# A change to a kernel

A Trainium2 kernel in raw Bass. Each change is traced through the code before it is run; then its result is given, and at the end why.

## The inputs

From the reference program:

~~~python
D_MODEL = 1024
BATCH = 1
SEQ = 256
DEPTH = 2
N_MIXERS = 2
D_FF = 2816
HG_HEADS = 8
HG_KEY = D_MODEL // HG_HEADS
HG_VAL = D_MODEL // HG_HEADS
HG_CHUNK = 64
FOX_HEADS = 16
FOX_HEAD_DIM = D_MODEL // FOX_HEADS
Q_BLOCK = 128
N_HG_LAYERS = (DEPTH + 1) // 2
N_FOX_LAYERS = DEPTH // 2
EPS = 1e-6
MASK_VALUE = -1e30
MIN_GATE = 1e-30
N_MEM = 256
N_MIXERS_2 = 3
HEAD_DIM = 64
MIX_HEADS = 12
MIX_WIDTH = MIX_HEADS * HEAD_DIM
XA_HEADS = 4
XA_WIDTH = XA_HEADS * HEAD_DIM
OUT_IN = MIX_WIDTH + XA_WIDTH
ROPE_THETA = 500000.0
ROT_DIM = HEAD_DIM // 4
LN_EPS = 1e-5
RMS_EPS = 1e-6
DEEPNORM_ALPHA = (2.0 * DEPTH) ** 0.25
DEEPNORM_BETA = (8.0 * DEPTH) ** -0.25
NSA_KV_HEADS = 4
NSA_GROUP = MIX_HEADS // NSA_KV_HEADS
NSA_KV_WIDTH = NSA_KV_HEADS * HEAD_DIM
CMP_LEN = 32
CMP_STRIDE = 16
CMP_HIDDEN = 128
SEL_BLOCK = 64
SEL_TOPK = 16
WINDOW = 512
NSA_QBLOCK = 32
NSA_IN = MIX_WIDTH + 6 * NSA_KV_WIDTH + 3 * MIX_HEADS + XA_WIDTH
MLA_Q_RANK = 256
MLA_KV_RANK = 128
def setup_inputs(seed=0):
    out = dict(first_inputs(seed))
    for name, value in second_inputs(seed + 1).items():
        if name != "x":
            out[name + "_2"] = value
    return out
def setup_inputs(seed=0):
    import zlib
    import numpy as np
    out = dict(_drawn_inputs(seed))
    spreads = {}
    factors = {'fox_q_norm_g': 6.041,
     'fox_k_norm_g': 5.54,
     'nsa_cmp_pe_2': 7.529,
     'mla_q_norm_2': 8.0,
     'mla_kv_norm_2': 8.0,
     'moe_b_grp_2': 8.0,
     'moe_b_exp_2': 8.0}
    for name, (base, spread) in spreads.items():
        noise = np.random.default_rng([zlib.crc32(name.encode()), seed]).standard_normal(out[name].shape)
        drawn = base * np.exp(spread * noise) if base else spread * noise
        out[name] = __import__('jax').numpy.asarray(drawn.astype(out[name].dtype))
    for name, factor in factors.items():
        out[name] = (out[name] * factor).astype(out[name].dtype)
    return out
~~~

## The kernel

This version passes the check below. Parts that the changes do not touch are left out, as marked.

~~~python
from contextlib import ExitStack
import numpy as np
import concourse.bass as bass
from concourse import mybir
F32 = mybir.dt.float32
F32R = mybir.dt.float32r
BF16 = mybir.dt.bfloat16
I32 = mybir.dt.int32
U32 = mybir.dt.uint32
ALU = mybir.AluOpType
ACT = mybir.ActivationFunctionType
X_AXIS = mybir.AxisListType.X
ds = bass.ds
P = 128
D = 1024
KD = D // P
T = 256
TT = T // P
FF = 2816
HG_H, HG_CHUNK = 8, 64
# ... lines 21 to 34 left out
ARENA = 17408
NSA_ROT, NSA_THETA = 16, 500000.0
MLA_THETA = 10000.0
C_IDENT, C_ONES, C_EPS, C_LNEPS = 0, 128, 256, 257
# ... lines 39 to 43 left out
C_INVN, C_INVM = C_RESET + 256, C_RESET + 257
# ... lines 45 to 51 left out
def constants():
# ... lines 53 to 56 left out
    for first, half, at in [(0, 8, C_ROTN), (64, 8, C_ROTN), (64, 16, C_ROTM)]:
# ... lines 58 to 74 left out
    for first in (0, 64):
        c[first:first + NSA_ROT, C_INVN] = np.tile(inv(NSA_THETA, NSA_ROT), 2)
# ... lines 77 to 93 left out
    def wait(self, eng, n=None):
# ... lines 95 to 108 left out
    def wait_free(self, eng, n, turns=0):
# ... lines 110 to 114 left out
        self.psum = psum
        self.ready = [ctx.enter_context(nc.semaphore(f"bank_ready_{b}")) for b in range(4)]
        self.free = [ctx.enter_context(nc.semaphore(f"bank_free_{b}")) for b in range(4)]
        self.number, self.done_at, self.own = {}, {}, [0] * 4
# ... lines 119 to 125 left out
        self.number[name], self.done_at[name] = len(self.number), (sem, value)
# ... lines 127 to 142 left out
    def wait_read(self, eng, name):
        n = self.number[name]
        eng.wait_ge(self.free[n % 4], n // 4 + 1)
R_NORM, R_LB, R_HGN, R_LNG, R_LNB, R_FQ, R_FK, R_MQ, R_MKV, N_ROWS = 0, 48, 56, 57, 89, 121, 122, 123, 125, 126
class Core:
    def __init__(self, ctx, nc, a):
# ... lines 149 to 171 left out
        with ExitStack() as split:
            split.enter_context(nc.sbuf_tensor("before_units", [P, ARENA + 4 * KD * T], F32))
# ... lines 174 to 178 left out
        self.sq = f32("squares", [P, KD, T])
# ... lines 180 to 183 left out
        self.normed = self.y[:].rearrange("p (u b t) -> p u b t", u=2, b=2)
        self.plan = f32("moe_plan", [1, 2], I32)
        self.std, self.rstd = f32("std", [P, T]), f32("rstd", [P, T])
# ... lines 187 to 191 left out
        self.zeros = f32("zeros", [P, 512], BF16)
        self.psum = ctx.enter_context(nc.psum_tensor("banks", [P, 8, 512], F32))
        self.acc = self.psum[:, 0:4, :].rearrange("p b (h t) -> p (b h) t", h=2)
        self.banks = Banks(ctx, nc, self.psum)
        s = lambda n: ctx.enter_context(nc.semaphore(n))
        self.s = s
        self.ident_ready, self.params_ready = s("ident_ready"), s("params_ready")
        self.const_ready, self.zero_ready, self.rows_ready = s("const_ready"), s("zero_ready"), s("rows_ready")
        self.x_ready = s("x_ready")
        self.x_turns = 0
        self.norm_sq, self.xn_ready, self.norm_rstd = s("norm_sq"), s("xn_ready"), s("norm_rstd")
        self.xs_hi, self.xs_lo = s("xs_hi"), s("xs_lo")
        self.norms, self.splits, self.xn_tiles, self.ffns, self.his = 0, 0, 0, 0, 0
        self.norm_sum, self.norm_std = s("norm_sum"), s("norm_std")
        self.piece_hi, self.piece_lo, self.piece_used = s("piece_hi"), s("piece_lo"), s("piece_used")
        self.n_pieces = 0
        self.gu_hi, self.gu_lo, self.out_hi, self.out_lo = s("gu_hi"), s("gu_lo"), s("out_hi"), s("out_lo")
        self.gu_ready, self.out_used, self.h_ready = s("gu_ready"), s("out_used"), s("h_ready")
        self.gu_normed = s("gu_normed")
        self.sg_ready, self.h_prod = s("sg_ready"), s("h_prod")
        self.steps = 0
# ... lines 213 to 232 left out
        self.first_gate, self.gate_hi, self.gate_lo = s("first_gate"), s("gate_hi"), s("gate_lo")
# ... lines 234 to 255 left out
    def keep_busy(self, pe, out, n, cols=512):
        for _ in range(n):
            pe.matmul(out[:, 0:cols], self.zeros[:, 0:P], self.zeros[:, 0:cols], start=True, stop=True, skip_group_check=True)
    def const(self, at, n, p=P):
        return self.c[0:p, at:at + n]
# ... lines 261 to 264 left out
    def ones(self):
        return self.const(C_ONES, P)
class Start:
# ... lines 268 to 273 left out
        self.turn = k.x_turns
# ... lines 275 to 284 left out
        for at, n, src in [
            (R_NORM, 48, a["norm_g"].rearrange("l n (k p) -> (l n k) p", p=P)),
            (R_LB, 8, a["hg_lb_logits"].rearrange("l (k p) -> (l k) p", p=P)),
            (R_HGN, 1, a["hg_out_norm_g"]),
            (R_LNG, 32, a["ln_g_2"].rearrange("l n (k p) -> (l n k) p", p=P)),
            (R_LNB, 32, a["ln_b_2"].rearrange("l n (k p) -> (l n k) p", p=P)),
# ... lines 291 to 298 left out
    def pool(self, eng):
        k = self.k
        eng.memset(k.zeros[:], 0.0).then_inc(k.zero_ready, 1)
        eng.wait_ge(k.x_ready, 4)
# ... lines 303 to 321 left out
    def dve(self, dve):
        k, b = self.k, self.k.banks
        for q in range(4):
            src = b.wait(dve, f"x{q}")
            ins = dve.tensor_copy(k.x[:, 2 * q:2 * q + 2, :].rearrange("p k t -> p (k t)"), src)
            ins.then_inc(k.x_ready, 1)
            if q == 0:
                dve.wait_ge(k.x_ready, 1)
                b.release(dve, "x0")
                src = b.wait(dve, "params")
                dve.tensor_copy(k.param[:, 0:N_ROWS], src[:, 0:N_ROWS]).then_inc(k.params_ready, 1)
                b.read(dve.tensor_copy(k.pe_cols[:], src[:, P:P + 32]), "params")
        dve.wait_ge(k.x_ready, 4)
# ... lines 335 to 337 left out
class RmsNorm:
    def __init__(self, k, row):
        self.k, self.row, self.i, self.turn, self.first = k, row, k.norms, k.x_turns, k.xn_tiles
# ... lines 341 to 343 left out
    def act_squares(self, act):
        k = self.k
        for c in range(4):
            act.wait_ge(k.x_ready, 4 * (self.turn - 1) + c + 1)
            act.activation(k.sq[:, 2 * c:2 * c + 2], k.x[:, 2 * c:2 * c + 2], ACT.Square).then_inc(k.norm_sq, 1)
    def pe(self, pe):
        k = self.k
        out = k.banks.claim(pe, f"norm{self.i}")[:, 0:T]
        for kk in range(KD):
            if kk % 2 == 0:
                pe.wait_ge(k.norm_sq, 4 * self.i + kk // 2 + 1)
            last = pe.matmul(out, k.ones, k.sq[:, kk], start=kk == 0, stop=kk == KD - 1)
        k.banks.filled(last, f"norm{self.i}")
        k.keep_busy(pe, k.psum[:, 0, :], 26)
    def act_std(self, act):
        k = self.k
        src = k.banks.wait(act, f"norm{self.i}")[:, 0:T]
        k.banks.read(act.activation(k.std[:], src, ACT.Sqrt, bias=k.const(C_EPS, 1), scale=1.0 / D), f"norm{self.i}")
    def dve(self, dve):
        k = self.k
        k.banks.wait_read(dve, f"norm{self.i}")
        dve.reciprocal(k.rstd[:], k.std[:]).then_inc(k.norm_rstd, 1)
        dve.wait_ge(k.norm_rstd, self.i + 1)
        for kk in range(KD):
            g = k.param[:, R_NORM + self.row * KD + kk:R_NORM + self.row * KD + kk + 1]
            dve.scalar_tensor_tensor(out=k.xn[:, kk], in0=k.x[:, kk], scalar=g, in1=k.rstd[:],
                                     op0=ALU.mult, op1=ALU.mult).then_inc(k.xn_ready, 1)
    def wait_xn(self, eng, tiles=KD):
# ... lines 372 to 377 stand in the diff
        k.norms += 1
        k.steps += steps
        k.splits += 1
        self.ffn, self.hi0 = k.ffns, k.his
        k.ffns += 1
# ... lines 383 to 390 stand in the diff
    def sp(self, eng):
        k, r, half = self.k, self.k.ring, self.body // 2
        turns = (self.steps // 2) // half
        def load(f, i, more):
# ... lines 395 to 402 left out
        if not self.j0:
# ... lines 404 to 406 left out
        with eng.Fori(0 if self.j0 else 1, turns) as i:
            for f in range(half):
                load(f, i, i * (half // SLOTS))
        for f in range(turns * half, self.steps // 2):
# ... lines 411 to 426 left out
    def act_first_gate(self, act):
# ... lines 428 to 430 left out
        act.wait_ge(k.gu_ready, 1)
        act.activation(self.first_tile(k.w_hi, 0), self.first_tile(None, 0), ACT.Copy).then_inc(k.gate_hi, 1)
    def act_first_rest(self, act):
        k = self.k
        k.ring.wait_full(act, self.fills[0])
        act.activation(self.first_tile(k.w_hi, 1), self.first_tile(None, 1), ACT.Copy).then_inc(k.gu_hi, 1)
        act.wait_ge(k.out_used, 1)
        raw = k.ring.slot(self.fills[0])[:, 4096:4096 + D]
        act.activation(k.w_hi[:, 0, 2048:3072], raw, ACT.Copy).then_inc(k.out_hi, 1)
    def dve_first_gate(self, dve):
        k = self.k
        dve.wait_ge(k.gate_hi, 1)
        dve.tensor_tensor(self.first_tile(k.w_lo, 0), self.first_tile(None, 0), self.first_tile(k.w_hi.bitcast(F32), 0),
                          ALU.subtract).then_inc(k.gate_lo, 1)
    def dve_first_rest(self, dve):
        k = self.k
        dve.wait_ge(k.gu_hi, 1)
        dve.tensor_tensor(self.first_tile(k.w_lo, 1), self.first_tile(None, 1), self.first_tile(k.w_hi.bitcast(F32), 1),
                          ALU.subtract).then_inc(k.gu_lo, 1)
        self.dve_split_out(dve, 0, 0)
    def act_split(self, act, j, base, more):
        k, n = self.k, self.fills[j // 2]
        b, jj, raw = j % 2, j % 2, k.ring.slot(n)
        k.ring.wait_full(act, n, more)
        act.wait_ge(k.gu_ready, base + 1)
        act.activation(k.w_hi[:, b, 0:2048].rearrange("p (k n) -> p k n", n=P),
                       raw[:, 0:4096].rearrange("p (k n) -> p k n", n=256)[:, :, jj * P:(jj + 1) * P],
                       ACT.Copy).then_inc(k.gu_hi, 1)
        act.wait_ge(k.out_used, base + 1)
        act.activation(k.w_hi[:, b, 2048:3072], raw[:, 4096 + jj * D:4096 + (jj + 1) * D],
                       ACT.Copy).then_inc(k.out_hi, 1)
    def dve_split_gu(self, dve, j, base):
        k, n = self.k, self.fills[j // 2]
        b, jj, raw = j % 2, j % 2, k.ring.slot(n)
        dve.wait_ge(k.gu_hi, base + 1)
        dve.tensor_tensor(k.w_lo[:, b, 0:2048].rearrange("p (k n) -> p k n", n=P),
                          raw[:, 0:4096].rearrange("p (k n) -> p k n", n=256)[:, :, jj * P:(jj + 1) * P],
                          k.w_hi[:, b, 0:2048].bitcast(F32).rearrange("p (k n) -> p k n", n=P),
                          ALU.subtract).then_inc(k.gu_lo, 1)
    def dve_split_out(self, dve, j, base):
        k, n = self.k, self.fills[j // 2]
        b, jj, raw = j % 2, j % 2, k.ring.slot(n)
        dve.wait_ge(k.out_hi, base + 1)
        dve.tensor_tensor(k.w_lo[:, b, 2048:3072], raw[:, 4096 + jj * D:4096 + (jj + 1) * D],
                          k.w_hi[:, b, 2048:3072].bitcast(F32), ALU.subtract).then_inc(k.out_lo, 1)
    def dve_release(self, dve, j, base):
        if j % 2 == 1:
            dve.wait_ge(self.k.out_lo, base + 1)
            dve.sem_inc(self.k.ring.free[self.fills[j // 2] % SLOTS], 1)
    def dve_normed(self, dve, j, base):
# ... lines 481 to 487 stand in the diff
        act.wait_ge(k.gu_normed, 2 * base + 1)
        act.activation(k.sg[:, b], k.normed[:, 0, b], ACT.Silu).then_inc(k.sg_ready, 1)
    def dve_hidden(self, dve, j, base):
        k, b = self.k, j % 2
        dve.wait_ge(k.sg_ready, base + 1)
        dve.wait_ge(k.gu_normed, 2 * base + 2)
        left, right = k.sg[:, b], k.normed[:, 1, b]
        dve.tensor_tensor(k.h32[:, b], left, right, ALU.mult).then_inc(k.h_prod, 1)
        dve.wait_ge(k.out_used, base + 1)
        dve.tensor_tensor(k.h_hi[:, b], left, right, ALU.mult).then_inc(k.h_prod, 1)
        dve.wait_ge(k.h_prod, 2 * base + 2)
        dve.tensor_tensor(k.h_lo[:, b], k.h32[:, b], k.h_hi[:, b].bitcast(F32), ALU.subtract).then_inc(k.h_ready, 1)
    def pool(self, pool):
        pass
    def pe_three(self, pe, out, w_hi, w_lo, m_hi, m_lo, start, stop):
# ... lines 503 to 524 stand in the diff
        pe.wait_ge(k.h_ready, base + 3)
        for n in range(KD):
            at = 2048 + n * P
            last = self.pe_three(pe, k.acc[:, n], k.w_hi[:, b, at:at + P], k.w_lo[:, b, at:at + P],
                                 k.h_hi[:, b], k.h_lo[:, b], False, True)
# ... lines 530 to 545 stand in the diff
                self.pe_gate_up(pe, (t + 1) % 2, i * 2 + (self.j0 + t + 1))
                self.pe_down(pe, t % 2, i * 2 + (self.j0 + t))
# ... lines 548 to 553 stand in the diff
    def act_input(self, act):
        k = self.k
        for c in range(4):
            tiles = slice(2 * c, 2 * c + 2)
# ... lines 558 to 568 stand in the diff
            if not self.j0 and c == 2:
                self.dve_first_gate(dve)
            for kk in (2 * c, 2 * c + 1):
                dve.wait_ge(k.xs_hi, self.hi0 + kk + 1)
                ins = dve.scalar_tensor_tensor(out=k.x_lo[:, kk], in0=k.x[:, kk], scalar=self.gain(kk),
                                               in1=k.x_hi[:, kk].bitcast(F32), op0=ALU.mult, op1=ALU.subtract)
            ins.then_inc(k.xs_lo, 1)
# ... lines 576 to 582 stand in the diff
        else:
# ... lines 584 to 625 stand in the diff
        k = self.k
        for c in range(4):
            dve.scalar_tensor_tensor(out=k.x[:, 2 * c:2 * c + 2], in0=k.acc[:, 2 * c:2 * c + 2], scalar=0.5,
                                     in1=k.x[:, 2 * c:2 * c + 2], op0=ALU.mult, op1=ALU.add).then_inc(k.x_ready, 1)
# ... lines 630 to 636 left out
class Finish:
    def __init__(self, k):
        self.k = k
        self.turn = k.x_turns
        k.banks.plan("y0", "y1", "y2", "y3")
        self.stored, self.turned = k.s("stored"), k.s("turned")
        self.y = k.arena[:, 0:TT * D].rearrange("p (t d) -> p t d", t=TT)
    def pe(self, pe):
        k, b = self.k, self.k.banks
        pe.wait_ge(k.x_ready, 4 * self.turn)
# ... lines 647 to 657 left out
    def sp(self, eng):
        k, b = self.k, self.k.banks
        for q in range(4):
            b.wait_read(eng, f"y{q}")
            eng.dma_start(k.a["out"][0, (q // 2) * P:(q // 2 + 1) * P, (q % 2) * 512:(q % 2 + 1) * 512],
                          self.y[:, q // 2, (q % 2) * 512:(q % 2 + 1) * 512]).then_inc(self.stored, 16)
# ... lines 664 to 669 stand in the diff
            some = blocks[at:at + per_fill]
            n = self.k.ring.plan(len(some))
            for i, (name, src) in enumerate(some):
                self.block_fill[name] = (n, i, src)
    def sp_blocks(self, eng, names=None):
        k, last = self.k, None
# ... lines 676 to 687 left out
        for kk in range(KD):
            last = pe.matmul(out, w(kk), moving[:, kk], start=kk == 0, stop=kk == KD - 1)
        return last
    def plan_pieces(self, fill, w, cols, per):
        k, made = self.k, []
        for kk in range(0, KD, per):
# ... lines 694 to 711 left out
        self.in_split, self.cat_split, self.hi0 = self.k.splits, self.k.splits + 1, self.k.his
# ... lines 713 to 716 left out
    def pe_wait_input(self, pe):
        pe.wait_ge(self.k.xs_lo, 4 * self.in_split + 4)
    def pe_three(self, pe, out, left, right, start, stop):
        (l_hi, l_lo), (r_hi, r_lo) = left, right
        pe.matmul(out, l_hi, r_hi, start=start, stop=False, skip_group_check=True)
        pe.matmul(out, l_hi, r_lo, start=False, stop=False, skip_group_check=True)
        return pe.matmul(out, l_lo, r_hi, start=False, stop=stop, skip_group_check=True)
    def pe_tile(self, pe, out, made, n, x, split=None):
        for i, m in enumerate(made):
# ... lines 726 to 728 left out
            for j in range(per):
                kk = i * per + j
                if split is not None and kk % 2 == 0:
                    pe.wait_ge(self.k.xs_lo, 4 * split + kk // 2 + 1)
                last = self.pe_three(pe, out, (hi[:, j], lo[:, j]), (x[0][:, kk], x[1][:, kk]), kk == 0, kk == KD - 1)
            last.then_inc(self.k.piece_used, 1)
    def pe_columns(self, pe, name, split=None):
        k = self.k
        out = k.banks.claim(pe, name)
        for made, n, to in self.jobs[name]:
            self.pe_tile(pe, out[0:n, to:to + T], made, n, (k.half[1], k.half[0]), split)
    def pe_rows(self, pe, names):
        k = self.k
        made, width = self.jobs[names[0]]
        per = KD // len(made)
        banks = [k.banks.claim(pe, name) for name in names]
# ... lines 745 to 780 left out
    def act_input(self, act, src, wait):
        k = self.k
        for c in range(4):
            wait(act, c)
            act.activation(k.half[1][:, 2 * c:2 * c + 2], src[:, 2 * c:2 * c + 2], ACT.Copy).then_inc(k.xs_hi, 1)
    def dve_input(self, dve, src):
        k = self.k
        for c in range(4):
            cs = slice(2 * c, 2 * c + 2)
            dve.wait_ge(k.xs_hi, self.hi0 + c + 1)
            dve.tensor_tensor(k.half[0][:, cs], src[:, cs], k.half[1][:, cs].bitcast(F32), ALU.subtract).then_inc(k.xs_lo, 1)
# ... lines 792 to 797 left out
    def act_cat_hi(self, act, c):
        k = self.k
        act.wait_ge(self.cat_ready, c + 1)
        act.activation(k.half[0][:, 2 * c:2 * c + 2], k.cat[:, 2 * c:2 * c + 2], ACT.Copy).then_inc(k.xs_hi, 1)
        self.act_cat = c + 1
    def dve_cat_lo(self, dve, c):
        k, cs = self.k, slice(2 * c, 2 * c + 2)
        dve.wait_ge(k.xs_hi, self.hi0 + 4 + c + 1)
        dve.tensor_tensor(k.half[1][:, cs], k.cat[:, cs], k.half[0][:, cs].bitcast(F32), ALU.subtract).then_inc(k.xs_lo, 1)
# ... lines 807 to 813 left out
        self.turn = k.x_turns
# ... lines 815 to 837 left out
    def pe_out(self, pe):
        k, b = self.k, self.k.banks
        for n, half in self.out_order:
# ... lines 841 to 846 left out
            for j in range(4):
                kk = 4 * half + j
                if n == 0 and kk % 2 == 0:
                    pe.wait_ge(k.xs_lo, 4 * self.cat_split + kk // 2 + 1)
                last = self.pe_three(pe, out, (hi[:, j], lo[:, j]), (k.half[0][:, kk], k.half[1][:, kk]), n % 2 == 0 and kk == 0, kk == KD - 1)
            last.then_inc(k.piece_used, 1)
    def dve_out(self, dve, scale=1.0):
        k = self.k
        self.dve_pieces(dve, self.in_pieces + PIECES)
        for c in range(self.dve_cat, 4):
            self.dve_cat_lo(dve, c)
# ... lines 858 to 863 stand in the diff
            for done in ([], [0], [1], [2, 3])[c]:
                dve.wait_ge(k.x_ready, 4 * self.turn + done + 1)
                k.banks.release(dve, f"{self.out_name}_o{done}")
class Hgrn2(Mixer):
    STEPS, PER_STEP = 16, 2
    def __init__(self, k, norm):
        self.k, self.norm = k, norm
        a = k.a
        w = a["hg_w_in"][0]
        cols = lambda part, n: w[:, part * D + n * 256:part * D + (n + 1) * 256]
# ... lines 874 to 888 left out
        part = lambda n: ar[:, n * 2048:(n + 1) * 2048].rearrange("p (h t) -> p h t", h=HG_H)
        self.q, self.kk, self.f, self.g = part(0), part(1), part(2), part(3)
# ... lines 891 to 893 left out
        self.decay, at = [self.f], 5 * 2048
# ... lines 895 to 914 left out
        psum = self.k.psum
# ... lines 916 to 948 left out
        for part in "zq":
# ... lines 950 to 996 left out
    def act(self, act):
# ... lines 998 to 1001 left out
        self.act_input(act, k.xn, lambda eng, c: self.norm.wait_xn(eng, 2 * c + 2))
        self.act_pieces(act, "hg_z0")
        for name in self.names:
            self.act_pieces(act, self.ahead(name))
            part, n = name[3], int(name[4])
# ... lines 1007 to 1025 left out
        b.read(act.activation(self.root, src, ACT.Sqrt, bias=k.const(C_EPS, 1, HG_H), scale=1.0 / P), "hg_n")
# ... lines 1027 to 1029 left out
    def dve_step(self, dve, i):
        k, seq = self.k, self.k.dve_seq
        level, group = i // 2 - 1, i % 2
        hs, ms = slice(4 * group, 4 * group + 4), slice(8 * group, 8 * group + 8)
        src = self.step_banks(level, group)
        dve.wait_ge(self.scored, i + 1)
        if level < 0:
            dve.tensor_tensor(self.q[:, hs], self.q[:, hs], self.f[:, hs], ALU.mult).then_inc(self.stepped, 1)
            eye = k.ident.unsqueeze(1).to_broadcast([P, 8, P])
            dve.tensor_tensor(self.score[:, ms], src, eye, ALU.mult).then_inc(self.placed, 1)
            return
        L, nb = 1 << level, P >> level
        by = self.decay[level][:, hs].rearrange("p h (b a) -> p h b a", a=2)
        if level < 6:
            flat = lambda t, a: t[:, hs].rearrange("p h t -> p (h t)").rearrange("p (b a l) -> p b a l", a=2, l=L)[:, :, a, :]
            decay = lambda a: (self.decay[level][:, hs].rearrange("p h t -> p (h t)").rearrange("p (b a) -> p b a", a=2)[:, :, a:a + 1]
                               .to_broadcast([P, 4 * nb, L]))
            keys, queries, ahead, behind = flat(self.kk, 0), flat(self.q, 1), decay(1), decay(0)
        else:
            keys, queries = self.kk[:, hs, 0:L], self.q[:, hs, T - L:T]
            ahead, behind = by[:, :, 0, 1:2].to_broadcast([P, 4, L]), by[:, :, 1, 0:1].to_broadcast([P, 4, L])
        dve.wait_ge(self.stepped, i - 1)
        dve.wait_ge(self.f_ready, 3 + 2 * level + group if level else 4)
        seq.inc(dve.tensor_tensor(keys, keys, ahead, ALU.mult))
        dve.tensor_tensor(queries, queries, behind, ALU.mult).then_inc(self.stepped, 1)
        seq.wait(dve)
        if level < 6:
            dve.tensor_tensor(self.decay[level + 1][:, hs], by[:, :, :, 0], by[:, :, :, 1], ALU.mult).then_inc(self.f_ready, 1)
        mask = k.const(C_LEVEL + level * P, P).bitcast(U32).rearrange("p (b a l) -> p b a l", a=2, l=L)[:, :, 1, :]
        to = self.score[:, ms].rearrange("p m (b a l) -> p m b a l", a=2, l=L)[:, :, :, 1, :]
        dve.wait_ge(self.placed, i - 1)
        dve.copy_predicated(to, mask.unsqueeze(1).to_broadcast([P, 8, nb // 2, L]),
                            src.rearrange("p m (b l) -> p m b l", l=L)).then_inc(self.placed, 1)
    def dve(self, dve):
# ... lines 1064 to 1089 left out
        base = self.job_end["hg_q3"]
# ... lines 1091 to 1112 left out
class Attention(Mixer):
    TURN_LAG, COPY_LAG, VALUE_LAG, DEEP = 2, 3, 3, 4
    def plan_units(self, name, units, at):
# ... lines 1116 to 1119 left out
        part = lambda t: t.rearrange("p (r h t) -> p r h t", r=2, h=2)
# ... lines 1121 to 1129 left out
    def causal_unit(self, head, queries, keys, values, scale, gate=None, first=True, bias=None):
# ... lines 1131 to 1141 left out
    def tiles(self, u):
# ... lines 1143 to 1156 left out
        last = [None, None]
        for t, at, n in self.tiles(pair[0]):
# ... lines 1159 to 1187 left out
        at = 0
# ... lines 1189 to 1273 left out
        for t, at, w in self.tiles(pair[0]):
# ... lines 1275 to 1277 left out
    def dve_quarter(self, dve, q):
        k = self.k
        dve.wait_ge(k.att_out, self.u0 + self.quarter_end[q] + 1)
        tiles = slice(2 * q, 2 * q + 2)
# ... lines 1282 to 1285 left out
class Fox(Attention):
    def __init__(self, k, norm):
        self.k, self.norm = k, norm
# ... lines 1289 to 1305 left out
        part = lambda n: ar[:, n * 2048:(n + 1) * 2048].rearrange("p (h t) -> p h t", h=8)
        self.q, self.kk, self.g = part(0), part(1), part(2)
# ... lines 1308 to 1318 left out
        self.raw_ready, self.normed, self.wz_ready = s("raw"), s("normed"), s("wz")
# ... lines 1320 to 1346 left out
        for kk in range(KD):
# ... lines 1348 to 1378 left out
    def act(self, act):
# ... lines 1380 to 1389 left out
        for name in self.names:
            self.act_pieces(act, self.ahead(name))
            part, n = name[4], int(name[5])
# ... lines 1393 to 1420 left out
    def dve(self, dve):
# ... lines 1422 to 1426 left out
        def norm(kind):
# ... lines 1428 to 1478 left out
class Rope:
# ... lines 1480 to 1482 left out
        self.k, self.turn = k, k.x_turns
        self.sined = k.s("rope_sined")
        self.angle, self.turns, self.half = (k.arena[:, n * 512:(n + 1) * 512].rearrange("p (r t) -> p r t", r=2) for n in range(3))
# ... lines 1486 to 1490 left out
        act.activation(self.half, self.angle, ACT.Sin, scale=0.5).then_inc(self.sined, 1)
    def dve(self, dve):
# ... lines 1493 to 1500 left out
        steps = [
# ... lines 1502 to 1518 left out
        self.before = k.x_turns
# ... lines 1520 to 1533 left out
        for kk in range(KD):
# ... lines 1535 to 1539 left out
        for kk in range(KD):
# ... lines 1541 to 1590 left out
        for kk in (KD - 2, KD - 1):
# ... lines 1592 to 1646 left out
        for part, to in (("mk", self.mk), ("mv", self.mv)):
# ... lines 1648 to 1650 left out
class Memory(Attention):
# ... lines 1652 to 1664 left out
    def dve_rotate(self, dve, name, raw, out, cos, sin, shape):
# ... lines 1666 to 1670 left out
        first = seq.n
# ... lines 1672 to 1699 left out
        self.first, self.then = ("kc", "vc", "ks", "kw", "vs", "vw"), ("q0", "q1", "q2", "xq", "gt")
# ... lines 1701 to 1904 left out
        after = dict(zip(("kw", "q0", "q1", "q2", "xq"), enumerate(self.rotated)))
# ... lines 1906 to 1978 left out
        self.q, self.kk, self.v = cut(0, P, MLA_H, T), cut(3072, P, MLA_H, T), cut(6144, P, TT, MLA_H * HD)
# ... lines 1980 to 1982 left out
        self.std = cut(10496, P, 2, T)
# ... lines 1984 to 2102 left out
        for out, src, row, std in ((self.cq[:, 0], cq[:, 0:T], R_MQ, 0), (self.cq[:, 1], cq[:, T:2 * T], R_MQ + 1, 0),
                                   (self.ckv, ckv[:, 0:T], R_MKV, 1)):
# ... lines 2105 to 2122 left out
class Moe:
    GROUPS, SLOTS_N, STEPS, TURN = G_N, G_N + 1, 2 * E_G, 2 * E_G + 1
    def __init__(self, k, layer, norm):
        self.k, self.layer, self.turn = k, layer, k.x_turns
        k.x_turns += 1
        norm.moe = self
# ... lines 2129 to 2140 left out
        sq, wide = flat(k.sq[:]), flat(k.wide[:, 1])
        cut = lambda at, n: sq[:, at:at + 2 * n].rearrange("p (t n) -> p t n", t=2)
        self.logits, self.group, self.chosen, self.first = cut(0, 20), cut(40, 4), cut(48, 4), cut(56, 4)
# ... lines 2144 to 2155 left out
        self.w_hi, self.w_lo = pieces(k.w_hi), pieces(k.w_lo)
        x = lambda t: flat(t[:])[:, 0:D].rearrange("p (k n) -> p k n", n=P)
        self.x_hi, self.x_lo = x(k.x_hi), x(k.x_lo)
# ... lines 2159 to 2184 left out
        at = self.GROUPS * self.TURN
# ... lines 2186 to 2216 left out
        for kk in range(KD):
# ... lines 2218 to 2228 left out
        both = self.group.rearrange("p t n -> p (t n)")
# ... lines 2230 to 2263 left out
    def pe_gather(self, pe, slot, c):
        k, b = self.k, self.k.banks
        first = isinstance(slot, int)
        at = slice(0, P) if first else ds(slot * P, P)
# ... lines 2268 to 2270 left out
        for kk in range(4 * c, 4 * c + 4):
# ... lines 2272 to 2275 left out
    def pe_three(self, pe, out, m_hi, m_lo, w_hi, w_lo, start, stop):
        pe.matmul(out, m_hi, w_hi, start=start, stop=False, skip_group_check=True)
        pe.matmul(out, m_lo, w_hi, start=False, stop=False, skip_group_check=True)
        return pe.matmul(out, m_hi, w_lo, start=False, stop=stop, skip_group_check=True)
    def pe_gate_up(self, pe, s, p, n):
        pe.wait_ge(self.sem["gu_lo"], n * 4 + (p + 1))
        kk = 4 * (s % 2) + p
        for n, out in enumerate((self.gate_bank(s // 2), self.up_bank(s // 2))):
            at = slice(n * 512, (n + 1) * 512)
            last = self.pe_three(pe, out, self.x_hi[:, kk], self.x_lo[:, kk],
                                 self.w_hi[:, p, at], self.w_lo[:, p, at], kk == 0, kk == KD - 1)
        last.then_inc(self.sem["gu_used"], 1)
# ... lines 2288 to 2307 left out
    def pe_slot(self, pe, i, count):
        k, sem = self.k, self.sem
        end = self.STEPS - 1
        for s in range(self.STEPS):
            e, turns = s // 2, s % 2 == 0
            if s < 2:
                pe.wait_ge(sem["xs_lo"], i * 2 + (2 * self.gather0 + s + 1))
# ... lines 2315 to 2329 left out
        for kk in range(KD):
# ... lines 2331 to 2333 left out
                pe.wait_ge(sem["xs_lo"], i * 2 + (2 * self.gather0 + 3))
            if kk == 6:
                pe.wait_ge(sem["xs_lo"], i * 2 + (2 * self.gather0 + 4))
# ... lines 2337 to 2398 left out
    def act_silu(self, act, i, e):
        sem, n = self.sem, self.expert(i, e)
        act.wait_ge(sem["gu_used"], self.step(i, 2 * e + 1) * 4 + 8)
        act.wait_ge(sem["hidden"], n + 2)
        act.activation(self.silu_gate, self.gate_bank(e), ACT.Silu).then_inc(sem["silu"], 1)
# ... lines 2404 to 2407 left out
    def act_slot(self, act, i, count):
        k, end = self.k, self.STEPS - 1
        act.activation(k.table[:], k.const(C_ONES, 1), ACT.Silu)
        for s in range(1, self.STEPS):
            e, turns = s // 2, s % 2 == 0
# ... lines 2413 to 2467 left out
    def dve_route(self, dve):
# ... lines 2469 to 2497 left out
        for t in range(TT):
            dve.tensor_scalar(self.place[:, t, 0:P], k.const(C_IOTA, P), self.pos[:, t, 0:1], None, ALU.is_equal).then_inc(sem["placed"], 1)
# ... lines 2500 to 2527 left out
    def dve_tokens(self, dve, gather, c):
        k, sem = self.k, self.sem
        dve.wait_ge(sem["xs_hi"], gather * 2 + (2 * self.gather0 + c + 1))
        dve.tensor_tensor(self.x_lo[:, 4 * c:4 * c + 4], k.psum[:, 2 + c, :].rearrange("p (k n) -> p k n", n=P),
                          self.x_hi[:, 4 * c:4 * c + 4].bitcast(F32), ALU.subtract).then_inc(sem["xs_lo"], 1)
    def dve_gate_up(self, dve, s, p, n):
        sem = self.sem
        dve.wait_ge(sem["gu_hi"], n * 4 + (p + 1))
        dve.tensor_tensor(self.gate_up_piece(s, p, self.w_lo), self.gate_up_piece(s, p),
                          self.gate_up_piece(s, p, self.w_hi.bitcast(F32)), ALU.subtract).then_inc(sem["gu_lo"], 1)
    def dve_down(self, dve, d, j, n):
        sem = self.sem
        dve.wait_ge(sem["dn_hi"], n * 2 + (j + 1))
        dve.tensor_tensor(self.down_piece(d, j, self.w_lo), self.down_piece(d, j),
                          self.down_piece(d, j, self.w_hi.bitcast(F32)), ALU.subtract).then_inc(sem["dn_lo"], 1)
# ... lines 2543 to 2554 left out
    def dve_slot(self, dve, i, count):
# ... lines 2556 to 2560 left out
        for s in range(1, self.STEPS):
            e, turns = s // 2, s % 2 == 0
# ... lines 2563 to 2570 left out
            else:
                dve.wait_ge(sem["gu_lo"], self.step(i, s) * 4 + 4)
# ... lines 2573 to 2580 left out
    def dve_end(self, dve, i, ahead):
# ... lines 2582 to 2600 left out
        if ahead:
            for p in (2, 3):
                self.dve_gate_up(dve, 0, p, self.step(i + 1, 0))
            dve.wait_ge(sem["gu_lo"], self.step(i + 1, 0) * 4 + 4)
# ... lines 2605 to 2622 left out
def make_stages(k, stages):
    a = k.a
    made = []
    order = [
        lambda: Ffn(k, FF // P, swiglu_sources(a, 0, 0), 0),
        lambda: Hgrn2(k, RmsNorm(k, 1)),
        lambda: Ffn(k, FF // P, swiglu_sources(a, 0, 1), 2),
        lambda: Ffn(k, FF // P, swiglu_sources(a, 1, 0), 3),
        lambda: Fox(k, RmsNorm(k, 4)),
        lambda: Ffn(k, FF // P, swiglu_sources(a, 1, 1), 5),
        lambda: Nsa(k),
        lambda: LayerNorm(k, 0),
        lambda: Moe(k, 0, made[-1]),
        lambda: LayerNorm(k, 1, MemoryRows(k, 1, "mla", (11008, 11520, 12032, 0))),
        lambda: Mla(k, made[-1].memory),
        lambda: LayerNorm(k, 2),
        lambda: Moe(k, 1, made[-1]),
        lambda: LayerNorm(k, 3),
# ... lines 2641 to 2646 stand in the diff
         'nsa_cmp_pe_2', 'nsa_cmp_w1_2', 'nsa_cmp_w2_2', 'mla_w_in_2', 'mla_q_norm_2', 'mla_w_uq_2',
         'mla_kv_norm_2', 'mla_w_ukv_2', 'mem_w_kv_2', 'w_out_2', 'ln_g_2', 'ln_b_2', 'moe_w_grp_2', 'moe_b_grp_2',
         'moe_w_exp_2', 'moe_b_exp_2', 'moe_w_gate_2', 'moe_w_up_2', 'moe_w_down_2']
def build(nc, a, stages=99):
    with ExitStack() as ctx:
        k = Core(ctx, nc, a)
        start = Start(k)
        made = make_stages(k, stages)
# ... lines 2655 to 2657 left out
        def _(sp):
            start.sp(sp)
            for stage in made:
# ... lines 2661 to 2663 left out
        def _(act):
            start.act_dma(act)
            act.wait_ge(k.ident_ready, 16)
            for stage in made:
                stage.act(act)
        @block.vector
        def _(dve):
            for sem in k.ring.free:
                dve.sem_inc(sem, 1)
            dve.sem_inc(k.gu_ready, 2)
            dve.sem_inc(k.out_used, 2)
            dve.sem_inc(k.h_ready, 2)
# ... lines 2676 to 2705 left out
~~~

## The check

Each version is built for the chip and then run in the instruction-level simulator with its race detector on. The run must end, and the outputs must be finite and agree with the reference within bounds. A version can fail by a data race, a semaphore race, a deadlock, NaN or inf, wrong values, a read of memory that it has not written, or a refusal by the build. The simulator fills memory that was never written with NaN and refuses most reads of bytes that still belong to an earlier tile.

## Change 1, to the kernel above

~~~diff
--- before.py
+++ after.py
@@ -372,6 +372,7 @@
         eng.wait_ge(self.k.xn_ready, self.first + tiles)
 class Ffn:
     PARTS = 3
+    following = None
     def __init__(self, k, steps, sources, row):
         self.k, self.steps, self.sources, self.row = k, steps, sources, row
         self.j0, self.split, self.norm, self.turn = k.steps, k.splits, k.norms, k.x_turns
@@ -383,8 +384,8 @@
         k.his += KD
         self.fills = [k.ring.plan(3) for _ in range(steps // 2)]
         self.body = 2 * SLOTS
-        self.turns = (steps - 1) // self.body
-        self.rest = steps - 1 - self.turns * self.body
+        self.turns = (steps - 2) // self.body
+        self.bank0 = len(k.banks.number)
         k.x_turns += 1
     def fill_more(self, i):
         return i * (48 * self.body // 6)
@@ -481,7 +482,7 @@
         k, b = self.k, j % 2
         dve.wait_ge(k.gu_ready, base + 3)
         for part in range(2):
-            dve.tensor_tensor(k.normed[:, part, b], k.psum[:, 4 + b, part * T:(part + 1) * T], k.rstd[:], ALU.mult).then_inc(k.gu_normed, 1)
+            dve.tensor_tensor(k.normed[:, part, b], self.ring_bank(b)[:, part * T:(part + 1) * T], k.rstd[:], ALU.mult).then_inc(k.gu_normed, 1)
     def act_silu(self, act, j, base):
         k, b = self.k, j % 2
         act.wait_ge(k.h_ready, base + 1)
@@ -503,22 +504,67 @@
         pe.matmul(out, w_hi, m_hi, start=start, stop=False, skip_group_check=True)
         pe.matmul(out, w_hi, m_lo, start=False, stop=False, skip_group_check=True)
         return pe.matmul(out, w_lo, m_hi, start=False, stop=stop, skip_group_check=True)
-    def pe_gate_up(self, pe, b, base, first=False):
-        k = self.k
-        if self.j0 or not first:
-            pe.wait_ge(k.gu_lo, base + 1)
+    def ring_bank(self, n):
+        return self.k.psum[:, 4 + (self.bank0 + n) % 4, :]
+    def pe_half(self, pe, b, part, kk):
+        k, at = self.k, (part * KD + kk) * P
+        return self.pe_three(pe, self.ring_bank(b)[:, part * T:(part + 1) * T], k.w_hi[:, b, at:at + P], k.w_lo[:, b, at:at + P],
+                             k.x_hi[:, kk], k.x_lo[:, kk], kk == 0, kk == KD - 1)
+    def pe_gate_up(self, pe, b, base):
+        k = self.k
+        pe.wait_ge(k.gu_lo, base + 1)
         pe.wait_ge(k.h_ready, base + 1)
         for part in range(2):
-            if first and not self.j0:
-                pe.wait_ge(k.gu_lo if part else k.gate_lo, 1)
             for kk in range(KD):
-                if first and part == 0 and kk % 2 == 0:
+                last = self.pe_half(pe, b, part, kk)
+        last.then_inc(k.gu_ready, 1)
+    def pe_clear(self, pe, bank):
+        k = self.k
+        pe.matmul(k.psum[:, bank, :], k.zeros[:, 0:P], k.zeros[:], start=True, stop=True, skip_group_check=True)
+    def pe_very_first(self, pe):
+        k = self.k
+        self.pe_sums(pe)
+        k.banks.wait_read(pe, "params")
+        for part in range(2):
+            pe.wait_ge(k.gu_lo if part else k.gate_lo, 1)
+            for kk in range(KD):
+                if part == 0 and kk % 2 == 0:
                     pe.wait_ge(k.xs_lo, 4 * self.split + kk // 2 + 1)
-                at = (part * KD + kk) * P
-                last = self.pe_three(pe, k.psum[:, 4 + b, part * T:(part + 1) * T],
-                                     k.w_hi[:, b, at:at + P], k.w_lo[:, b, at:at + P],
-                                     k.x_hi[:, kk], k.x_lo[:, kk], kk == 0, kk == KD - 1)
+                last = self.pe_half(pe, 0, part, kk)
         last.then_inc(k.gu_ready, 1)
+        for bank in range(4):
+            self.pe_clear(pe, bank)
+    def pe_first(self, pe):
+        k = self.k
+        out = [self.ring_bank(0)[:, part * T:(part + 1) * T] for part in range(2)]
+        tile = lambda w, part, kk: w[:, 0, (part * KD + kk) * P:(part * KD + kk + 1) * P]
+        pe.wait_ge(k.h_ready, self.j0 + 1)
+        if self.follows_ffn:
+            k.keep_busy(pe, self.ring_bank(2), 5)
+        pe.wait_ge(k.gu_lo, self.j0 + 1)
+        for kk in range(KD):
+            if kk % 2 == 0:
+                pe.wait_ge(k.x_ready, 4 * (self.turn - 1) + kk // 2 + 1)
+                self.pe_clear(pe, kk // 2)
+            pe.wait_ge(k.xs_hi, self.hi0 + kk + 1)
+            for part in range(2):
+                for w in (k.w_hi, k.w_lo):
+                    pe.matmul(out[part], tile(w, part, kk), k.x_hi[:, kk], start=kk == 0 and part == 0 and w is k.w_hi, stop=False,
+                              skip_group_check=True)
+        for kk in range(KD):
+            if kk % 2 == 0:
+                pe.wait_ge(k.xs_lo, 4 * self.split + kk // 2 + 1)
+            for part in range(2):
+                last = pe.matmul(out[part], tile(k.w_hi, part, kk), k.x_lo[:, kk], start=False, stop=kk == KD - 1, skip_group_check=True)
+        last.then_inc(k.gu_ready, 1)
+        self.pe_sums(pe)
+    def pe_sums(self, pe):
+        k, out = self.k, self.ring_bank(2)[:, 0:T]
+        for kk in range(KD):
+            if kk % 2 == 0:
+                pe.wait_ge(k.norm_sq, 4 * self.norm + kk // 2 + 1)
+            last = pe.matmul(out, k.ones, k.sq[:, kk], start=kk == 0, stop=kk == KD - 1)
+        last.then_inc(k.norm_sum, 1)
     def pe_down(self, pe, b, base):
         k = self.k
         pe.wait_ge(k.out_lo, base + 1)
@@ -530,16 +576,10 @@
         last.then_inc(k.out_used, 1)
     def pe(self, pe):
         k = self.k
-        out = k.psum[:, 0, 0:T]
-        for kk in range(KD):
-            if kk % 2 == 0:
-                pe.wait_ge(k.norm_sq, 4 * self.norm + kk // 2 + 1)
-            last = pe.matmul(out, k.ones, k.sq[:, kk], start=kk == 0, stop=kk == KD - 1)
-        last.then_inc(k.norm_sum, 1)
-        self.pe_gate_up(pe, 0, self.j0, first=True)
-        pe.wait_ge(k.norm_std, self.ffn + 1)
-        for bank in range(4):
-            pe.matmul(k.psum[:, bank, :], k.zeros[:, 0:P], k.zeros[:], start=True, stop=True, skip_group_check=True)
+        if self.j0:
+            self.pe_first(pe)
+        else:
+            self.pe_very_first(pe)
         turns, rest = divmod(self.steps - 1, 2)
         with pe.Fori(0, turns) as i:
             for t in range(2):
@@ -548,6 +588,7 @@
         for j in range(2 * turns, self.steps - 1):
             self.pe_gate_up(pe, (j + 1) % 2, self.j0 + j + 1)
             self.pe_down(pe, j % 2, self.j0 + j)
+        pe.wait_ge(k.norm_std, self.ffn + 1)
         self.pe_down(pe, (self.steps - 1) % 2, self.j0 + self.steps - 1)
     def gain(self, kk):
         return self.k.param[:, R_NORM + self.row * KD + kk:R_NORM + self.row * KD + kk + 1]
@@ -558,11 +599,17 @@
             if not self.j0 and c == 2:
                 self.act_first_gate(act)
             act.wait_ge(k.x_ready, 4 * (self.turn - 1) + c + 1)
-            act.activation(k.sq[:, tiles], k.x[:, tiles], ACT.Square).then_inc(k.norm_sq, 1)
-            if not self.j0 and c == 0:
-                act.wait_ge(k.params_ready, 1)
+            if not self.j0:
+                act.activation(k.sq[:, tiles], k.x[:, tiles], ACT.Square).then_inc(k.norm_sq, 1)
+                if c == 0:
+                    act.wait_ge(k.params_ready, 1)
             for kk in (2 * c, 2 * c + 1):
                 act.activation(k.x_hi[:, kk], k.x[:, kk], ACT.Copy, scale=self.gain(kk)).then_inc(k.xs_hi, 1)
+    def act_squares(self, act):
+        k = self.k
+        for c in range(4):
+            tiles = slice(2 * c, 2 * c + 2)
+            act.activation(k.sq[:, tiles], k.x[:, tiles], ACT.Square).then_inc(k.norm_sq, 1)
     def dve_input(self, dve):
         k = self.k
         for c in range(4):
@@ -576,7 +623,7 @@
     def act_std(self, act):
         k = self.k
         act.wait_ge(k.norm_sum, self.ffn + 1)
-        act.activation(k.std[:], k.psum[:, 0, 0:T], ACT.Sqrt, bias=k.const(C_EPS, 1), scale=1.0 / D).then_inc(k.norm_std, 1)
+        act.activation(k.std[:], self.ring_bank(2)[:, 0:T], ACT.Sqrt, bias=k.const(C_EPS, 1), scale=1.0 / D).then_inc(k.norm_std, 1)
     def act(self, act):
         if self.j0:
             self.act_split(act, 0, self.j0, 0)
@@ -584,42 +631,57 @@
             act.wait_ge(self.k.zero_ready, 1)
             act.activation(self.k.root_of_zero[:], self.k.zeros[:, 0:1], ACT.Sqrt)
         self.act_input(act)
-        if not self.j0:
+        if self.j0:
+            self.act_squares(act)
+            self.act_split(act, 1, self.j0 + 1, 0)
+            self.act_std(act)
+        else:
             self.act_first_rest(act)
-        self.act_std(act)
+            self.act_std(act)
+            self.act_split(act, 1, self.j0 + 1, 0)
         with act.Fori(0, self.turns) as i:
             for t in range(self.body):
-                self.act_split(act, t + 1, i * self.body + (self.j0 + t + 1), self.fill_more(i))
                 self.act_silu(act, t, i * self.body + (self.j0 + t))
-        for j in range(self.turns * self.body, self.steps - 1):
-            self.act_split(act, j + 1, self.j0 + j + 1, 0)
+                self.act_split(act, t + 2, i * self.body + (self.j0 + t + 2), self.fill_more(i))
+        for j in range(self.turns * self.body, self.steps - 2):
             self.act_silu(act, j, self.j0 + j)
-        self.act_silu(act, self.steps - 1, self.j0 + self.steps - 1)
+            self.act_split(act, j + 2, self.j0 + j + 2, 0)
+        for j in (self.steps - 2, self.steps - 1):
+            self.act_silu(act, j, self.j0 + j)
+    def dve_root(self, dve):
+        k = self.k
+        dve.wait_ge(k.norm_std, self.ffn + 1)
+        dve.reciprocal(k.rstd[:], k.std[:]).then_inc(k.norm_rstd, 1)
+        dve.wait_ge(k.norm_rstd, self.norm + 1)
     def dve_step(self, dve, j, base):
-        self.dve_split_gu(dve, j + 1, base + 1)
         self.dve_normed(dve, j, base)
         self.dve_split_out(dve, j + 1, base + 1)
         self.dve_hidden(dve, j, base)
         self.dve_release(dve, j + 1, base + 1)
     def dve(self, dve):
         k = self.k
+        self.dve_input(dve)
         if self.j0:
-            self.dve_split_gu(dve, 0, self.j0)
             self.dve_split_out(dve, 0, self.j0)
-        self.dve_input(dve)
-        if not self.j0:
+            self.dve_split_gu(dve, 1, self.j0 + 1)
+            self.dve_root(dve)
+        else:
             self.dve_first_rest(dve)
-        dve.wait_ge(k.norm_std, self.ffn + 1)
-        dve.reciprocal(k.rstd[:], k.std[:]).then_inc(k.norm_rstd, 1)
-        dve.wait_ge(k.norm_rstd, self.norm + 1)
+            self.dve_root(dve)
+            self.dve_split_gu(dve, 1, self.j0 + 1)
         with dve.Fori(0, self.turns) as i:
             for t in range(self.body):
                 self.dve_step(dve, t, i * self.body + (self.j0 + t))
-        for j in range(self.turns * self.body, self.steps - 1):
+                self.dve_split_gu(dve, t + 2, i * self.body + (self.j0 + t + 2))
+        for j in range(self.turns * self.body, self.steps - 2):
             self.dve_step(dve, j, self.j0 + j)
+            self.dve_split_gu(dve, j + 2, self.j0 + j + 2)
+        self.dve_step(dve, self.steps - 2, self.j0 + self.steps - 2)
         j = self.steps - 1
         self.dve_normed(dve, j, self.j0 + j)
         self.dve_hidden(dve, j, self.j0 + j)
+        if self.following:
+            self.following.dve_split_gu(dve, 0, self.following.j0)
         dve.wait_ge(k.out_used, self.j0 + self.steps + 2)
         self.dve_residual(dve)
     def dve_residual(self, dve):
@@ -664,6 +726,7 @@
         eng.wait_ge(self.stored, 64)
 class Mixer:
     block_fill = None
+    following = None
     def plan_blocks(self, blocks, per_fill=3):
         self.block_fill = self.block_fill or {}
         for at in range(0, len(blocks), per_fill):
@@ -858,6 +921,8 @@
         for c in range(4):
             cs, name = slice(2 * c, 2 * c + 2), f"{self.out_name}_o{c}"
             self.dve_pieces(dve, f"out{min(2 * c + 3, KD - 1)}")
+            if c == 3 and self.following:
+                self.following.dve_split_gu(dve, 0, self.following.j0)
             src = k.banks.wait(dve, name).rearrange("p (k t) -> p k t", k=2)
             dve.scalar_tensor_tensor(out=k.x[:, cs], in0=k.x[:, cs], scalar=scale, in1=src,
                                      op0=ALU.mult, op1=ALU.add).then_inc(k.x_ready, 1)
@@ -2641,6 +2706,9 @@
     ]
     for n, make in enumerate(order[:stages]):
         made.append(make())
+        if n and isinstance(made[n], Ffn):
+            made[n - 1].following = made[n]
+            made[n].follows_ffn = isinstance(made[n - 1], Ffn)
     return made
 NAMES = ['x', 'norm_g', 'ffn_w_in', 'ffn_w_out', 'hg_w_in', 'hg_lb_logits', 'hg_out_norm_g', 'hg_w_out', 'fox_w_in',
          'fox_b_f', 'fox_q_norm_g', 'fox_k_norm_g', 'fox_w_out', 'mem_2', 'positions_2', 'nsa_w_in_2',
~~~

### Trace

1. The hunks, in order.
- `Ffn` gets `following = None`. `turns` becomes `(steps - 2) // body`, `rest` goes, and `bank0 = len(k.banks.number)` is new.
- `dve_normed` reads `ring_bank(b)`, which is PSUM bank 4 + (bank0 + b) % 4, in place of bank 4 + b.
- PE: `pe_half`, `pe_clear`, `pe_very_first`, `pe_first` and `pe_sums` are new. The sums move from bank 0 to `ring_bank(2)`, and the `norm_std` wait moves to before the last `pe_down`.
- ACT: squares come after the `x_hi` copies when `j0` is nonzero, `act_std` reads `ring_bank(2)`, and the loop runs silu(t), then split(t+2).
- DVE: `dve_root` is new, gate/up splits run two steps ahead, and the next FFN's first split is done by the stage before it (`following`, in `Ffn.dve` and in `dve_out` at c == 3).
- `make_stages` sets `following` and `follows_ffn`.

2. Attributes. `follows_ffn` is read only in `pe_first`, which runs when `j0` is nonzero. Stage 0 has j0 = 0, and every later Ffn has n > 0, so the name exists wherever it is read.

3. Step counts. FF // P = 22 steps, so splits 0 and 1 are done ahead, the loop and tail cover silu 0..19 with splits 2..21, and silu 20 and 21 follow. On DVE, steps 0..19 each add split_gu 2..21, then step 20 does split_out(21), and step 21 does normed and hidden. Every split happens once. `body` is even, so the parities in the Fori hold.

4. Does running two ahead deadlock? ACT split(j+2) waits `gu_ready >= base+1` with base = j0+j+2. The semaphore starts at 2, so this is gate_up(j). Its second part waits for down(j), which needs h_ready of j and gate_up(j+1). DVE already did split_gu(j+1), split_out(j) and hidden(j). For j = 0, PE runs gate_up(0), gate_up(1), down(0), and ACT silu(0) precedes split(2). For j = 19, ACT waits on down(19), which needs gate_up(20), split one trip earlier. There is no cycle.

5. Does `pe_first` accumulate correctly? Only kk = 0, part 0, w_hi has start=True. It clears the bits of the whole 2 KiB bank and writes the first 256 columns. The w_lo matmul adds. Part 1's first matmul has start=False and finds clear bits, so it overwrites, as the Trainium skill's PSUM page describes for groups on disjoint columns. The x_lo pass then adds to both. The three products are all present.

6. Early clearing of acc banks. `pe_clear(kk // 2)` follows `x_ready >= 4*(turn-1)+c+1`. After an FFN, DVE residual c reads exactly bank c and posts that increment, so the clear is ordered. After a mixer, `x_ready` comes from reading `_o{c}`; mixer reads of banks 0-3 feed the concatenated input that comes before those outputs.

7. Ring banks after a mixer. The last four planned names are o0..o3, if nothing follows them in the plan, so ring_bank(0), (1), (2) are the banks of o0, o1, o2. `pe_first` writes ring_bank(0) after x_ready c = 0, which DVE posts on its read of o0. The sums go to ring_bank(2) after x_ready c = 3. After an FFN, `keep_busy` writes ring_bank(2), last read by the former `act_std`; PE waited `norm_std` before that stage's last down. Both are ordered.

8. Ring banks handed to the next mixer. At FFN end PE has waited `h_ready >= base+3` for step 21, which follows both normed reads, and has waited norm_std. Later claims are safe.

9. The early `following.dve_split_gu`. It waits `gu_hi >= j0'+1`. ACT reaches `act_split(0)` after its last silu, and `gu_ready >= j0'+1` needs only gate_up(j0'-2). Nothing there waits on DVE's residual. The w_lo slot 0 has had its readers finish through that same wait. For a mixer, the place of its weight pieces is left out; ACT already writes w_hi slot 0 without waiting for the out projection, so the printed lines give no conflict.

10. Now `pe_very_first`, with the first FFN after Start. It begins `self.pe_sums(pe)`, whose first wait is `pe.wait_ge(k.norm_sq, 1)`. Start names five banks in the printed lines: x0, x1, x2, x3 and params. With five names bank0 = 5, so ring_bank(2) is bank 4 + 7 % 4 = 7, the bank of the name numbered 3. Before the change the sums went to bank 0, outside the named ring, so no read of a named bank mattered.

11. Who still reads bank 7? `Start.dve` copies x0 (x_ready 1), then waits for params and copies it twice, then copies x1, x2, x3. ACT runs Square for c = 0 after `x_ready >= 1` and posts norm_sq 1. PE may then write bank 7 with kk = 0, start=True. In the order x0..x3, params, bank 7 is x3; in the order x0, params, x1, x2, x3 it is x2; with params fourth it is params. x0 is the only name whose read `norm_sq >= 1` proves finished, and it is the first one used.

12. Does another line close it? `k.banks.wait_read(pe, "params")` stands after `pe_sums`, and would cover params and the x0 copy before it, not x1, x2 or x3. The gates' wait on `gate_lo` does follow all of `Start.dve`, but also comes after the sums. The kk = 2, 4, 6 waits come after the first write. `pe_sums` makes no `claim`, so no `free` wait applies. PE's own transposes are in order, but that says nothing of the DVE read. The body of `Start.pe` is left out; a closing wait for x_ready 4 there would save it, and none is printed.

13. Is overlap likely in time? DVE has two params copies and up to three 512-column fp32 PSUM copies after x0, while ACT needs one Square of 512 columns. PE's write can land during or before the DVE copy of x2 or x3. The Trainium skill's PSUM page says that two engines on one bank and quadrant collide with no arbitration, so this is a bank conflict as well as an unordered overwrite.

14. Weighing. The loop skew, accumulation flags and hand-over between FFNs hold. The weak place is the first FFN's sums in a ring bank whose Start occupant DVE may not yet have read, with only `norm_sq >= 1` before it. The race detector would be expected to report that before any output is compared. The doubt rests on the left-out Start lines.

Verdict before the run: it fails with a data race (chance of passing: 33 in 100).

### Result

The version failed with a data race.

~~~text
PsumBankConflict: PSUM bank conflict (core 0): DVE READ(banks) and the earlier PE WRITE(banks) both use PSUM bank 7, partitions 0-31, and nothing orders them: the earlier instruction is PE instruction #20 and engine DVE is only synchronized with PE instructions through #14.
Prior Instruction I-7294 :  PE Matmult out=[dt.float32@banks_set+3584:[[4096, 128], [1, 256]]] in=[dt.float32@squares_set+256:[[2048, 128], [1, 256]], dt.float32@consts_set+128:[[2557, 128], [1, 128]]] start_tensor_calc=False stop_tensor_calc=False tile_size=(128, 128) tile_position=(0, 0) 
Current Instruction I-3645 : DVE TensorCopy wait:S[bank_ready_3]>=1 out=[dt.float32@x_res_set+1024:[[2048, 128], [1, 512]]] in=[dt.float32@banks_set+3584:[[4096, 128], [1, 512]]]  update:S[x_ready]++1
Prior Instruction Traceback:
  File
~~~

## Trying a fix

Steps 10 to 12 found it: PE #20 writes bank 7 with tile 1 of `squares`, while the DVE copy to `x_res_set+1024`, q = 2, still reads x2 under `bank_ready_3`. PE needs that copy's increment, the third of `x_ready`, before `pe_sums`; the shared `pe_sums` needs no change.

~~~diff
--- before.py
+++ after.py
@@ -524,4 +524,5 @@
     def pe_very_first(self, pe):
         k = self.k
+        pe.wait_ge(k.x_ready, 3)
         self.pe_sums(pe)
         k.banks.wait_read(pe, "params")
~~~

The third `x_ready` increment sits on the DVE copy that reads bank 7, so PE's first sum follows that read. `Start.dve` reaches it without the sums, so no cycle appears. The gate half follows `gate_lo`, after all of `Start.dve`. The main risk is a hidden second fault, such as the early `following.dve_split_gu` in `dve_out` overwriting mixer pieces whose place is left out, or a ring handover. Chance of passing: 77 in 100.

The patched version passed the check.

The run confirms that a wait for the third `x_ready` orders the x2 read before the sums; the patched version was not run on a chip. It cures the fault with a wait on the very copy that reads bank 7; the DVE work before that copy comes with it in program order. The matmuls for `kk` = 0 and 1 can no longer run beside the x1 and x2 copies. Those for `kk` = 2 and 3 already needed `norm_sq` 2, hence `x_ready` 2, and now follow the x2 copy too. The `kk` = 4 matmul already needed `norm_sq` 3, hence `x_ready` 3. The other hunks passed together, and none is proven alone.

## Why change 1 failed

The rule that decides the case is the message's: two engines on one PSUM bank and the same partitions must be ordered, and the Trainium skill's PSUM page agrees. Here `norm_sq` 1 proves only the x0 copy finished. Before the change the first FFN's sums went to `k.psum[:, 0, 0:T]`, outside the ring, so they could not meet the DVE's read of a named bank.

A chip is exposed too: the sums overwrite columns 0 to 255 of x2 if they land before the copy, and an overlap is an unarbitrated collision. Not run.

The trace in hindsight. Steps 10 to 12 decided it. The failing run settles step 11's open naming: the occupant is x2, name number 3, not x3 or params. It also settles step 12's doubt about the left-out body of `Start.pe`: nothing there ordered the pair. Step 7 rested on an unseen plan order after mixers, and step 9 on the unseen place of mixer pieces; the patched version passed with both left as they were.

To carry over. When a result that used a fixed PSUM bank is moved into a rotating ring by direct index instead of `claim`, compute the physical bank for the first use and find a wait that covers the read of the name that last held it.
